# A change to a kernel

A Trainium2 kernel in raw Bass. Each change is traced through the code before it is run; then its result is given, and at the end why.

## The inputs

From the reference program:

~~~python
D_MODEL = 1024
BATCH = 1
SEQ = 1024
DEPTH = 1
NORM_EPS = 1e-6
RWKV_HEAD = 64
RWKV_HEADS = 8
RWKV_DIM = RWKV_HEADS * RWKV_HEAD
DECAY_LORA = 64
ICLR_LORA = 64
GATE_LORA = 160
GN_EPS = 64e-5
MLA_HEADS = 8
Q_LORA = 256
KV_LORA = 128
NOPE_DIM = 64
ROPE_DIM = 32
V_DIM = 64
ROPE_THETA = 10000.0
Q_BLOCK = 128
D_FF = 4 * D_MODEL
RWKV_SIZES = (RWKV_DIM, RWKV_DIM, RWKV_DIM, DECAY_LORA, ICLR_LORA, GATE_LORA)
RWKV_COLS = 3 * RWKV_DIM + DECAY_LORA + ICLR_LORA + GATE_LORA
IN_SIZES = (RWKV_COLS, Q_LORA, KV_LORA, ROPE_DIM, D_MODEL, D_MODEL)
IN_COLS = RWKV_COLS + Q_LORA + KV_LORA + ROPE_DIM + 2 * D_MODEL
kernel_name = 'hybrid_rwkv7_mla_gated_block'
_drawn_inputs = setup_inputs
def setup_inputs(seed: int = 0) -> dict:
    key = jax.random.key(seed)
    ks = jax.random.split(key, 32)
    f32 = jnp.float32
    L = DEPTH
    def nrm(k, shape, scale):
        return jax.random.normal(k, shape, f32) * scale
    def gain(k, shape):
        return 1.0 + 0.05 * jax.random.normal(k, shape, f32)
    return {
        'x': jax.random.normal(ks[0], (BATCH, SEQ, D_MODEL), f32),
        'positions': jnp.broadcast_to(jnp.arange(SEQ, dtype=jnp.int32)[None, :], (BATCH, SEQ)),
        'norm_mix': gain(ks[1], (L, D_MODEL)),
        'w_in': nrm(ks[2], (L, D_MODEL, IN_COLS), D_MODEL ** -0.5),
        'mu_shift': jax.random.uniform(ks[3], (L, RWKV_COLS), f32, 0.0, 1.0),
        'w0': jax.random.uniform(ks[4], (L, RWKV_DIM), f32, -6.0, 1.0),
        'w_up': nrm(ks[5], (L, DECAY_LORA, RWKV_DIM), 0.5 * DECAY_LORA ** -0.5),
        'a0': nrm(ks[6], (L, RWKV_DIM), 0.5),
        'a_up': nrm(ks[7], (L, ICLR_LORA, RWKV_DIM), 0.5 * ICLR_LORA ** -0.5),
        'g_up': nrm(ks[8], (L, GATE_LORA, RWKV_DIM), GATE_LORA ** -0.5),
        'k_k': 0.85 + 0.05 * jax.random.normal(ks[9], (L, RWKV_DIM), f32),
        'k_a': gain(ks[10], (L, RWKV_DIM)),
        'r_k': nrm(ks[11], (L, RWKV_HEADS, RWKV_HEAD), 0.1),
        'ln_w': gain(ks[12], (L, RWKV_DIM)),
        'ln_b': nrm(ks[13], (L, RWKV_DIM), 0.02),
        'w_o_rwkv': nrm(ks[14], (L, RWKV_DIM, D_MODEL), RWKV_DIM ** -0.5),
        'q_norm': gain(ks[15], (L, Q_LORA)),
        'w_uq': nrm(ks[16], (L, Q_LORA, MLA_HEADS * (NOPE_DIM + ROPE_DIM)), Q_LORA ** -0.5),
        'kv_norm': gain(ks[17], (L, KV_LORA)),
        'w_ukv': nrm(ks[18], (L, KV_LORA, MLA_HEADS * (NOPE_DIM + V_DIM)), KV_LORA ** -0.5),
        'w_o_mla': nrm(ks[19], (L, MLA_HEADS * V_DIM, D_MODEL), (MLA_HEADS * V_DIM) ** -0.5),
        'w_out': nrm(ks[20], (L, D_MODEL, D_MODEL), D_MODEL ** -0.5),
        'norm_ffn': gain(ks[21], (L, D_MODEL)),
        'w_ff_up': nrm(ks[22], (L, D_MODEL, D_FF), D_MODEL ** -0.5),
        'w_ff_down': nrm(ks[23], (L, D_FF, D_MODEL), D_FF ** -0.5),
        'norm_final': gain(ks[24], (D_MODEL,)),
    }
def setup_inputs(seed=0):
    import zlib
    import numpy as np
    out = dict(_drawn_inputs(seed))
    spreads = {}
    factors = {'w_up': 7.22,
     'k_k': 29.616,
     'k_a': 3.076,
     'ln_w': 17.054,
     'ln_b': 40.959,
     'q_norm': 8.0,
     'kv_norm': 8.0,
     'norm_ffn': 3.563,
     'r_k': 3.512}
    for name, (base, spread) in spreads.items():
        noise = np.random.default_rng([zlib.crc32(name.encode()), seed]).standard_normal(out[name].shape)
        drawn = base * np.exp(spread * noise) if base else spread * noise
        out[name] = jnp.asarray(drawn.astype(out[name].dtype))
    for name, factor in factors.items():
        out[name] = (out[name] * factor).astype(out[name].dtype)
    return out
~~~

## The kernel

This version passes the check below. Parts that the changes do not touch are left out, as marked.

~~~python
import numpy as np
import concourse.bass as bass
from concourse import mybir
from contextlib import ExitStack
F32, F32R, I32 = mybir.dt.float32, mybir.dt.float32r, mybir.dt.int32
ALU = mybir.AluOpType
ACT = mybir.ActivationFunctionType
AXX = mybir.AxisListType.X
P = 128
T, D, FF = 1024, 1024, 4096
NT, KD, NF = T // P, D // P, FF // P
HALF = 512
NH = 8
RH = 64
RD = NH * RH
RC = RD // P
# ... lines 17 to 23 left out
CH = 64
NC = T // CH
BL = 32
# ... lines 27 to 65 left out
BANKS = (2, 6, 7, 4, 5, 3, 0, 1)
# ... lines 67 to 108 left out
UP_AT = {wp: n for n, wp in enumerate(UP_ORDER)}
# ... lines 110 to 112 left out
for _n, _wp in enumerate(UP_ORDER):
# ... lines 114 to 119 left out
ADDED = {cg: n + 1 for n, cg in enumerate(add_order())}
# ... lines 121 to 137 left out
def program(nc, a, out):
# ... lines 139 to 151 left out
    with ctx:
# ... lines 153 to 201 left out
        tt, zl, xg = place(107.25, ("tt", [P, NT * NH, CH], F32), ("zl", [P, NT * NH, BL], F32), ("xg", [P, NT * NH, BL], F32))
        (mq_even, mq_odd, ysq, lnw, lnb, nat, yc, taw, tat, statebd, state, usb, wv, bonus_odd) = place(
            11, ("mq_even", [P, 3, RC, 3, CH], F32), ("mq_odd", [P, 3, RC, 3, CH], F32), ("ysq", [P, RD], F32),
            ("lnw", [P, RD], F32), ("lnb", [P, RD], F32), ("nat", [P, 3, RC, 4, P], F32), ("yc", [P, 3, RD], F32),
            ("taw", [P, 2, RD], F32), ("tat", [P, 2, 2, RC, CH], F32),
            ("statebd", [P, 4, RC, P], F32), ("state", [P, 2, RC, RH], F32),
            ("usb", [P, 2, RD], F32), ("wv", [P, 2, 256], F32), ("bonus_odd", [P, RD], F32))
        stmp, = place(9.75, ("stmp", [P, RC, RH], F32))
        vT, = place(91, ("vT", [P, NT, RC, P], F32))
        assert top["mq_even"] <= 91 and top["tt"] <= 139.3125 and top["zdif"] == 203.3125
# ... lines 212 to 275 left out
        z_raw = [place(at, (f"z_raw{n}", [P, 2, HALF], F32))[0] for n, at in enumerate((107, 111, 119, 123))]
# ... lines 277 to 290 left out
        ps = [ctx.enter_context(nc.psum_tensor(f"bank{i}", [P, 512], F32)) for i in range(8)]
# ... lines 292 to 382 left out
        s_nat = sem("naturals_evacuated")
        s_pr = [sem(f"products_head{h}") for h in range(2)]
        s_m = [sem(f"products_masked_head{h}") for h in range(2)]
# ... lines 386 to 389 left out
        s_we = sem("mv_evacuated")
        s_twm = sem("solved_mv_product")
        s_tw = sem("solved_mv_evacuated")
        s_tam = sem("solved_a_product")
        s_tat = sem("solved_a_evacuated")
        s_sbd = sem("state_block_diagonal")
        s_um = sem("u_product")
        s_us = sem("u_ready")
# ... lines 398 to 443 left out
                6: Again(s_xst, 32), 7: Again(s_zz, 128)}
        s_ld = [Again(s_x[b], 160) for b in range(2)]
        s_hx01 = (Again(s_or, 16), Again(s_ln, 32))
        s_ys = Again(s_pt, 96)
        s_dh, s_dl = Again(s_pe0, 64), Again(s_pv, 32)
        s_dp = Again(s_qp, 32)
        s_hl = Again(s_v, 128)
        s_hT, s_hTh, s_hTl = Again(s_tr, 2 * KD), Again(s_hi, 2 * KD), Again(s_lo, 2 * KD)
        dch, ach, pch = Chain(sem("dve_chain")), Chain(sem("act_chain")), Chain(sem("pool_chain"))
        x_d = a["x"][0].rearrange("(i p) d -> i p d", p=P)
        win = a["w_in"][0].rearrange("(k p) n -> p k n", p=P)
        def of_half(x, g):
            return x.rearrange("p (w i) -> p w i", w=2)[:, :, 4 * g:4 * g + 4]
        def c_bank(g, c):
            return ((0, 1, 2), (3, 0, 1))[g][c]
        def uq_parts(dst, src):
            heads = src.rearrange("p (h q) -> p h q", q=QH)
            rope = dst[:, 0:2 * 2 * P].rearrange("p (g w h d) -> p g w h d", g=2, w=2, d=ROPE)
            by_group = heads.rearrange("p (g h) q -> p g h q", g=2)
            half = ROPE // 2
            return [(rope[:, :, 0], by_group[:, :, :, NOPE:QH]),
                    (rope[:, :, 1, :, 0:half], by_group[:, :, :, NOPE + half:QH]),
                    (rope[:, :, 1, :, half:ROPE], by_group[:, :, :, NOPE:NOPE + half]),
                    (dst[:, 2 * 2 * P:].rearrange("p (h c) -> p h c", c=NOPE), heads[:, :, 0:NOPE])]
        def y_bank(i):
# ... lines 469 to 474 stand in the diff
            return x.rearrange("p (k t) -> p k t", t=P)
        def tr_bank(i, w):
            return 4 + 2 * (i % 2) + w
        with nc.Block() as block:
            @block.sync
            def _(sp):
                sp.dma_start(posi[0:NT, :], a["positions"][0].rearrange("(i p) -> i p", p=P)).then_inc(s_pos, 16)
                for i in range(4):
                    sp.dma_start(xt[:, i, :], x_d[i]).then_inc(s_x[i], 16)
                sp.dma_start(wc_raw[:], win[:, :, RWKV_COLS:RWKV_COLS + CC]).then_inc(s_wc, 16)
                sp.wait_ge(s_vec, 1)
                for name, rows, w in VROWS[4:]:
                    r0 = VAT[name]
                    src = a["r_k"][0].rearrange("(r q) k -> r (q k)", r=rows) if name == "r_k" else a[name][0].rearrange("(r w) -> r w", w=P)
                    sp.dma_start(vrow[r0:r0 + rows, 0:w], src).then_inc(s_vec, 16)
                for i in range(4, NT):
                    sp.dma_start(xt[:, i, :], x_d[i]).then_inc(s_x[i], 16)
                sp.dma_start(uq_raw[:], a["w_uq"][0].rearrange("(k p) n -> p k n", p=P)).then_inc(s_u, 16)
                sp.dma_start(ukv_raw[:], a["w_ukv"][0]).then_inc(s_u, 16)
                sp.dma_start(wau[0:64, :], a["w_up"][0]).then_inc(s_wau, 16)
                sp.dma_start(wau[64:128, :], a["a_up"][0]).then_inc(s_wau, 16)
                def load_w(w):
                    kind, n = WINDOWS[w]
                    col = n * P + (GATE0 if kind == "g" else 0)
                    sp.dma_start(w_raw[:, w % 2], win[:, :, col:col + P]).then_inc(s_w[w % 2], 16)
                def store_chunk(w):
# ... lines 501 to 508 left out
                    elif n == NRC - 1:
                        sp.wait_ge(s_zl, 2)
                        for q in range(TAIL_STORES):
                            for m, src in enumerate((zhigh[q * TW:(q + 1) * TW, w % 2, 1:TQ + 1], zlow[q * TW:(q + 1) * TW, 0:TQ])):
                                sp.dma_start(gt_dram[m, :, q * TQ:(q + 1) * TQ], src.bitcast(F32)).then_inc(s_spg, 16)
# ... lines 514 to 543 left out
                for w in range(NW + 1):
# ... lines 545 to 563 left out
                    if w == INV_FIRST + 6:
# ... lines 565 to 567 left out
                        for r in range(4):
                            sp.dma_start(tt[BL * r:BL * r + BL, :, BL * (r % 2):BL * (r % 2) + BL],
# ... lines 570 to 602 left out
                sp.wait_ge(s_tam, 1)
# ... lines 604 to 617 left out
                sp.wait_ge(s_tam, 2)
                sp.wait_ge(s_zl, 3)
                sp.dma_start(oraw[:], o_dram[:]).then_inc(s_or, 16)
                sp.wait_ge(s_nat, RC * NT)
                for h in range(2):
                    sp.wait_ge(s_m[h], 2 * NT)
                sp.wait_ge(s_spg, 16 * G_STORES)
                for r, m in enumerate((0, 0, 1)):
# ... lines 626 to 748 left out
            def _(pool):
# ... lines 750 to 769 left out
                for w, sign in enumerate((-1.0, 1.0)):
# ... lines 771 to 804 left out
                for r in (0, CH):
                    for w, kind in enumerate((1, 0, 1)):
# ... lines 807 to 817 left out
                nc.gpsimd.memset(tt[:], 0.0).then_inc(s_z0z, 1)
# ... lines 819 to 840 left out
                def make_bonus(i):
                    pool.wait_ge(s_nat, RC * (i + 1))
                    for c in range(RC):
                        for h in range(2):
                            v0 = slice(h * RH, (h + 1) * RH)
                            ins = nc.gpsimd.tensor_scalar(bonus(i)[:, c * P + h * RH:c * P + (h + 1) * RH], nat[:, i % 3, c, 3, v0],
# ... lines 847 to 857 left out
                for i in range(NT):
# ... lines 859 to 861 left out
                    if i == NT - 1:
                        pool.wait_ge(s_nat, RC * NT)
                        for h in range(2):
                            pool.wait_ge(s_m[h], 2 * NT)
# ... lines 866 to 885 left out
            def _(act):
# ... lines 887 to 906 left out
                for name, rows, w in VROWS[:4]:
                    r0 = VAT[name]
                    if name == "mu_tail":
                        for q in range(TAIL_STORES):
                            act.dma_start(vrow[r0:r0 + rows, q * w:(q + 1) * w],
                                          a["mu_shift"][0:1, RWKV_COLS - w:RWKV_COLS]).then_inc(s_vec, 16)
                        continue
                    src = a["mu_shift"][0, 0:rows * P] if name == "mu" else a[name][0]
                    act.dma_start(vrow[r0:r0 + rows, 0:w], src.rearrange("(r w) -> r w", w=P)).then_inc(s_vec, 16)
# ... lines 916 to 943 left out
                def round_uq(k):
                    for dst, src in uq_parts(uq_hi[:, k, :], uq_raw[:, k, :]):
                        ins = nc.scalar.activation(dst, src, ACT.Copy)
# ... lines 947 to 986 left out
                for n, (kind, g, j) in enumerate(OUTS):
# ... lines 988 to 998 left out
                def evac_fill(n, g, bank, func):
                    act.wait_ge(s_cp, NT + 3 + 2 * n + g)
                    act.wait_ge(s_wcl, KD + 2 + n)
                    nc.scalar.activation(fz[:, g * HALF:(g + 1) * HALF], ps[bank][:], func).then_inc(s_ce, 1)
# ... lines 1003 to 1096 left out
                def evac_l(c):
                    if c:
                        act.wait_ge(s_ls, 48 * c)
                    for h in range(2):
                        act.wait_ge(s_lm, 2 * c + h + 1)
                        src = ps[6 + h][:].rearrange("p (i s) -> p i s", s=CH)
                        for dst, r, s0 in ((lcs, 0, 0), (lcs, BL, BL), (lst[:], BL, 0)):
                            ins = nc.scalar.activation(dst.rearrange("p (i h s) -> p i h s", h=2, s=BL)[r:r + BL, :, h, :],
                                                       src[r:r + BL, :, s0:s0 + BL], ACT.Copy)
# ... lines 1106 to 1110 left out
                def inverse_second(c):
                    act.wait_ge(s_ibm, RC + c + 1)
                    nc.scalar.activation(tt[0:BL, 16 * c:16 * c + 16, BL:CH], ps[4 + c][0:BL, :].rearrange("p (n t) -> p n t", t=BL),
# ... lines 1114 to 1123 left out
                    if w + 1 < NW:
                        round_w(w + 1)
                    if w >= 1 and WINDOWS[w - 1] in (("z", 3 * RC), ("z", NRC - 2), ("z", NRC - 1)):
                        squash(w - 1)
                    for c in range(RC):
                        step = w - r_window(c)
                        if step == 1:
                            sigmoids(c)
                        if step == 2:
                            square_k(c)
                            decays(c)
                        if step == 3:
                            root_k(c)
                        if step == 6:
                            evac_l(c)
                for c in range(RC):
                    inverse_second(c)
                act.wait_ge(s_gs[0], 16 * stored_gates(NW - 1 - (NW - 1) % 2))
                act.wait_ge(s_gs[1], 16 * stored_gates(NW - 1 - NW % 2))
                def nat_evac(i, c):
                    act.wait_ge(s_tn, RC * i + c + 1)
                    if i >= 3:
                        act.wait_ge(s_ym, i - 2)
                        act.wait_ge(s_nv, i - 2)
                    nc.scalar.activation(nat[:, i % 3, c], ps[0][:].rearrange("p (w v) -> p w v", v=P), ACT.Copy).then_inc(s_nat, 1)
# ... lines 1149 to 1165 stand in the diff
                        act.wait_ge(s_ysr, i)
                    nc.scalar.activation(ysq[:], yc[:, i % 3, :], ACT.Square).then_inc(s_ysq, 1)
                def root_y(i):
                    act.wait_ge(s_yv, i + 1)
                    nc.scalar.activation(small[:, 48:56], small[:, 40:48], ACT.Sqrt).then_inc(s_yr, 1)
                def evac_y(i):
                    act.wait_ge(s_ytm, i + 1)
                    nc.scalar.activation(vT[:, i, :, :], ps[yT_bank(i)][:].rearrange("p (c t) -> p c t", t=P), ACT.Copy).then_inc(s_yt, 1)
                def o_high(c):
                    act.wait_ge(s_or, 16)
                    if c == 0:
                        act.wait_ge(s_tam, NT)
                    nc.scalar.activation(oin[0][:, c, :], oraw[:, c, :], ACT.Copy).then_inc(s_wch, 1)
                def round_gup(n):
                    if n == 0:
                        act.wait_ge(s_gup, 64)
                        nc.scalar.activation(gupt_hi[TW:2 * TW, :], gupt_in[TW:2 * TW, :], ACT.Copy).then_inc(s_zh, 1)
                    elif n == 1:
                        nc.scalar.activation(gup0_hi[:], gup0[:, 0:RD - P], ACT.Copy)
                        nc.scalar.activation(gup0_last[:], gup0[:, RD - P:RD], ACT.Copy).then_inc(s_zh, 1)
                    else:
                        nc.scalar.activation(gupt[0:TW, :], gupt_in[0:TW, :], ACT.Copy)
                        nc.scalar.activation(gupt[2 * TW:NS3, :], gupt_in[2 * TW:NS3, :], ACT.Copy).then_inc(s_zh, 1)
                for i in range(-1, NT):
                    j = i + 1
                    if j < NT:
                        nat_evac(j, 0)
                        nat_evac(j, 1)
                        w_evac(j, 0)
                    if i == NT - 1:
                        o_high(0)
                        o_high(1)
                    if i >= 2:
                        square_y(i - 2)
                    if i == NT - 1:
                        o_high(2)
                        o_high(3)
                    if j < NT:
                        nat_evac(j, 2)
# ... lines 1205 to 1217 stand in the diff
                def g_evac(n):
                    act.wait_ge(s_gm, n + 1)
                    c, g = n % RC, n // RC
                    nc.scalar.activation(gT[:, c, g * HALF:(g + 1) * HALF], ps[g_bank(n)][:], ACT.Copy).then_inc(s_ge, 1)
                def round_wo(b, loads, po):
                    act.wait_ge(s_x[0 + b], 16 + loads)
                    if po is not None:
                        act.wait_ge(s_po, po)
                    nc.scalar.activation(wo_hi[:, b], wo_raw[:, b], ACT.Copy).then_inc(s_uh, 1)
                def merged_hi(n, m0, halves=(0, 1)):
                    for g in halves:
                        act.wait_ge(s_mt, m0 + (g + 1))
                        act.wait_ge(s_ctl, 6 + 2 * RC)
                        nc.scalar.activation(mg[0][:, bass.ds(n, 1), g * HALF:(g + 1) * HALF], mtmp[:, g, :], ACT.Copy).then_inc(s_mgh, 1)
                def gated_high(g, c):
                    act.wait_ge(s_yg, RC * g + c + 1)
                    sl = slice(g * HALF, (g + 1) * HALF)
                    nc.scalar.activation(kt(yin[0][:, c, sl]), vT[:, 4 * g:4 * g + 4, c, :], ACT.Copy).then_inc(s_cth, 1)
                act.wait_ge(s_gup, 128)
                nc.scalar.activation(sg_r[:], sg_in[:], ACT.Copy)
                nc.scalar.activation(sgt_r[0:NS3, :], sgt_in[0:NS3, :], ACT.Copy).then_inc(s_zh, 1)
                round_wo(0, 32, None)
                g_evac(0)
                square_y(NT - 2)
                g_evac(1)
# ... lines 1243 to 1310 left out
                def rows_high(i):
                    if i < 4:
                        sl = slice(i * P, (i + 1) * P)
                        for w, raw in ((0, b11r), (1, b21r)):
                            act.wait_ge(*s_hT(2 * i + w + 1))
                            src = kt(ps[tr_bank(i, w)][:])
                            nc.scalar.activation(hT[0][:, 4 * w:4 * w + 4, sl], src, ACT.Copy).then_inc(s_hTh.sem, 1)
                            nc.scalar.activation(raw[:, :, sl], src, ACT.Copy).then_inc(s_raw.sem, 1)
# ... lines 1319 to 1333 left out
                def round_up(n):
                    w, g = UP_ORDER[n]
                    if w == "A22":
                        act.wait_ge(*s_ub[g % 2](16 * (g // 2 + 1)))
                        src = up_b[g % 2][:, 4:8, :]
                    elif w in wsum:
                        act.wait_ge(*s_ws(4 * g + ("S1", "S2", "S3", "S4").index(w) + 1))
                        src = wsum[w][:]
                    else:
                        act.wait_ge(*s_ua[g % 2](16 * (g // 2 + 1)))
                        src = up_a[g % 2][:, 0:4, :] if w == "A11" else up_a[g % 2][:, 4:8, :]
# ... lines 1345 to 1353 left out
                    nc.scalar.activation(split[up_place(w, g)][0][:], src, ACT.Copy).then_inc(s_uph.sem, 1)
# ... lines 1355 to 1359 left out
                def squared(n, dst, src):
                    nc.scalar.activation(dst, src, ACT.Relu).then_inc(s_fr, 1)
# ... lines 1362 to 1473 left out
            def _(dve):
# ... lines 1475 to 1554 left out
                for k in range(2):
                    dve.wait_ge(s_uh, k + 1)
                    for (dst, src), (hi, _) in zip(uq_parts(uq_lo[:, k, :], uq_raw[:, k, :]), uq_parts(uq_hi[:, k, :], uq_raw[:, k, :])):
                        ins = nc.vector.tensor_tensor(dst, src, hi.bitcast(F32), ALU.subtract)
# ... lines 1559 to 1593 left out
                for n, (kind, g, j) in enumerate(OUTS):
                    sl, bank = slice(g * HALF, (g + 1) * HALF), ps[BANKS[n % 8]]
# ... lines 1596 to 1598 left out
                    if kind == "x":
                        if 2 * g + j:
                            dve.wait_ge(s_rs, 2 * g + j)
                        nc.vector.tensor_tensor(rp_cos[:], bank[:], cosT[:, sl], ALU.mult).then_inc(s_qd, 1)
                    elif kind == "rot":
                        nc.vector.tensor_tensor(rp_sin[:], bank[:], sinT[:, sl], ALU.mult).then_inc(s_qd, 1)
                    elif kind == "v":
                        nc.vector.tensor_copy(vm[:, j, :], bank[:]).then_inc(s_qd, 1)
                    else:
                        nc.vector.tensor_copy((qT if kind == "q" else kT)[0:NOPE, 2 * j + 1, sl], bank[NOPE:P, :]).then_inc(s_qd, 1)
# ... lines 1609 to 1669 left out
                def shift(w):
                    n, slot = WINDOWS[w][1], w % 2
                    to = (ar[:, n, 1, :] if n < RC else zk[:, n - RC, :] if n < 2 * RC else zw[:] if n == 3 * RC else zdif[:])
# ... lines 1673 to 1688 left out
                    nc.vector.scalar_tensor_tensor(to, zdif[:], vcol[:, VAT["mu"] + n:VAT["mu"] + n + 1],
# ... lines 1690 to 1736 left out
                def evac_l(c):
                    if c:
                        dve.wait_ge(s_ls, 48 * c)
                    for h in range(2):
                        dve.wait_ge(s_lm, 2 * c + h + 1)
                        src = ps[6 + h][:].rearrange("p (i s) -> p i s", s=CH)
                        for dst, r, s0 in ((lcs, CH, 0), (lcs, CH + BL, BL), (lst[:], CH + BL, 0)):
                            ins = nc.vector.tensor_copy(dst.rearrange("p (i h s) -> p i h s", h=2, s=BL)[r:r + BL, :, h, :],
                                                        src[r:r + BL, :, s0:s0 + BL])
# ... lines 1746 to 1750 left out
                def inverse_second(c):
                    dve.wait_ge(s_ibm, RC + c + 1)
                    nc.vector.tensor_copy(tt[CH:CH + BL, 16 * c:16 * c + 16, BL:CH],
                                          ps[4 + c][CH:CH + BL, :].rearrange("p (n t) -> p n t", t=BL)).then_inc(s_ibd, 1)
                def invert(r0, r1):
# ... lines 1756 to 1758 left out
                    for r in range(r0, r1):
                        cols, rows = r + 1, BL - 1 - r
                        shape = [P, 2, cols, rows]
                        prod = xprod[:, :, 0:cols * rows].rearrange("p b (s t) -> p b s t", t=rows)
# ... lines 1763 to 1804 left out
                            take_bonus(c)
                        if step == 6:
                            evac_l(c)
                    if w == r_window(RC - 1) + 7:
                        spread_bonus()
                    if w >= 1 and WINDOWS[w - 1][0] == "z" and WINDOWS[w - 1][1] > 3 * RC:
                        late_low(w - 1)
                    if 0 <= w - INV_FIRST < 5:
                        invert(*INV_ROUNDS[w - INV_FIRST:w - INV_FIRST + 2])
                    if w == NW:
                        for c in range(RC):
                            inverse_first(c)
                for c in range(RC):
                    inverse_second(c)
                def mask(i, hs):
                    for h in range(2):
                        dve.wait_ge(s_pr[h], 2 * i + hs + 1)
                        if i >= 3:
                            dve.wait_ge(s_ym, i - 2)
                        nc.vector.tensor_tensor(mq[h][:, i % 3, 2 * hs:2 * hs + 2].rearrange("p c w t -> p c (w t)"),
                                                ps[1 + h][:, 0:384].rearrange("p (c q) -> p c q", c=2),
                                                cm3.unsqueeze(1).to_broadcast([P, 2, 3 * CH]), ALU.mult).then_inc(s_m[h], 1)
                def u_add(n):
                    i, r = n // 2, CH * (n % 2)
                    dve.wait_ge(s_um, n + 1)
                    dve.wait_ge(s_tw, 2 * (i + 1))
# ... lines 1831 to 1839 stand in the diff
                    dch(dve, nc.vector.tensor_tensor(stmp[:], ps[5][:, 256:512].rearrange("p (c v) -> p c v", v=RH),
                                                     state[:, n % 2], ALU.add))
                    if n >= 2:
                        dve.wait_ge(s_sbd, n - 1)
                    nc.vector.tensor_tensor(state[:, (n + 1) % 2], stmp[:], lam[:, :, n:n + 1].to_broadcast([P, RC, RH]),
                                            ALU.mult).then_inc(s_st, 1)
                def y_center(i):
                    dve.wait_ge(s_ym, i + 1)
                    y3 = ps[y_bank(i)][:].rearrange("p (h v) -> p h v", v=RH)
                    dch(dve, nc.vector.tensor_reduce(small[:, 32:40], y3, AXX, ALU.add))
                    dch(dve, nc.vector.tensor_scalar(small[:, 32:40], small[:, 32:40], 1.0 / RH, None, ALU.mult))
                    if i >= 3:
                        dve.wait_ge(s_ytm, i - 2)
                    nc.vector.tensor_tensor(yc[:, i % 3, :].rearrange("p (h v) -> p h v", v=RH), y3,
                                            small[:, 32:40].unsqueeze(2).to_broadcast([P, NH, RH]), ALU.subtract).then_inc(s_yc, 1)
                def y_var(i):
                    dve.wait_ge(s_ysq, i + 1)
                    nc.vector.tensor_reduce(small[:, 56:64], ysq[:].rearrange("p (h v) -> p h v", v=RH), AXX, ALU.add).then_inc(s_ysr, 1)
                    dve.wait_ge(s_ysr, i + 1)
                    nc.vector.tensor_scalar(small[:, 40:48], small[:, 56:64], 1.0 / RH, GN_EPS, ALU.mult, ALU.add).then_inc(s_yv, 1)
                def y_scale(i):
                    dve.wait_ge(s_yr, i + 1)
                    inv_root(small[:, 64:72], small[:, 48:56], small[:, 40:48], small[:, 72:80])
                    y = yc[:, i % 3, :].rearrange("p (h v) -> p h v", v=RH)
                    nc.vector.tensor_tensor(y, y, small[:, 64:72].unsqueeze(2).to_broadcast([P, NH, RH]), ALU.mult).then_inc(s_yn, 1)
# ... lines 1865 to 2141 left out
                def down_add(q, t):
                    n = down_adds(q - 1) + t * len(DOWN[q][4])
                    for rows, cols, sign in DOWN[q][4]:
                        h = hacc[:, 4 * rows + t, cols * HALF:(cols + 1) * HALF]
# ... lines 2146 to 2261 left out
            def _(pe):
# ... lines 2263 to 2277 left out
                def project_c(i, k0=0, k1=KD):
# ... lines 2279 to 2281 left out
                    for k in range(k0, k1):
# ... lines 2283 to 2285 left out
                        for m, (st, mv) in enumerate(((uT[0], wc_hi), (uT[1], wc_hi), (uT[0], wc_lo))):
# ... lines 2287 to 2290 left out
                def tables():
                    pe.wait_ge(s_tb, 1)
                    for n in range(TABLES):
                        src = (cosn[:].rearrange("p i h j -> p i (h j)"), sinn[:].rearrange("p i h w j -> p i (h w j)"))[n // 2]
                        for j in range(4):
                            ins = nc.tensor.transpose(ps[n][:, j * P:(j + 1) * P], src[:, 4 * (n % 2) + j, :], ident[:])
# ... lines 2297 to 2310 left out
                def first_gate(g):
                    pe.wait_ge(s_wcl, KD + 1)
                    for k in range(KD):
                        for m, (st, mv) in enumerate(((ew_hi, uT[0]), (ew_lo, uT[0]), (ew_hi, uT[1]))):
# ... lines 2315 to 2324 left out
                def project(n):
                    kind, g, j = OUTS[n]
                    bank = ps[BANKS[n % 8]]
# ... lines 2328 to 2347 left out
                    for m, (st, mv) in enumerate(terms):
                        ins = nc.tensor.matmul(bank[:], st, mv, start=(m == 0), stop=(m == len(terms) - 1))
# ... lines 2350 to 2414 left out
                def fill(bank, g, j0, j1):
                    for j in range(j0, j1):
                        k = j // 3
                        st, mv = ((fw_hi, uT[0]), (fw_lo, uT[0]), (fw_hi, uT[1]))[j % 3]
                        ins = nc.tensor.matmul(ps[bank][:], st[:, k, :], mv[:, k, g * HALF:(g + 1) * HALF],
# ... lines 2420 to 2460 left out
                def half_chunk(w, g):
# ... lines 2462 to 2472 left out
                    for k in range(KD):
                        for m, (st, mv) in enumerate(((w_hi, uT[0]), (w_lo, uT[0]), (w_hi, uT[1]))):
# ... lines 2475 to 2510 left out
                def l_products(c):
# ... lines 2512 to 2514 left out
                    for i in range(NT):
                        for h, m in ((0, 0), (1, 1), (0, 1), (1, 0)):
                            rows, tok = slice(64 * h, 64 * h + 64), slice(i * P + CH * m, i * P + CH * m + CH)
                            ins = nc.tensor.matmul(ps[6 + h][CH * m:CH * m + CH, i * CH:(i + 1) * CH], ar[rows, c, 0, tok], bT[rows, c, tok],
# ... lines 2519 to 2521 left out
                def inverse_first():
                    pe.wait_ge(s_zz, 16 * 8)
                    pe.wait_ge(*s_bn(1))
                    for n in range(NT * NH):
                        for m in range(2):
                            rows = slice(CH * m, CH * m + CH)
                            ins = nc.tensor.matmul(ps[4 + n // 16][CH * m:CH * m + BL, (n % 16) * BL:(n % 16 + 1) * BL],
                                                   zl[rows, n, :], tt[rows, n, BL:CH], start=True, stop=True)
                        if n % 16 == 15:
                            ins.then_inc(s_ibm, 1)
                def inverse_second():
                    for n in range(NT * NH):
# ... lines 2534 to 2536 left out
                        for m in range(2):
                            rows = slice(CH * m, CH * m + CH)
                            ins = nc.tensor.matmul(ps[4 + n // 16][CH * m:CH * m + BL, (n % 16) * BL:(n % 16 + 1) * BL],
                                                   zl[rows, n, :], xg[rows, n, :], start=True, stop=True)
# ... lines 2541 to 2544 left out
                    for c in range(RC):
                        step = w - r_window(c)
                        if step == 1:
                            pre(c)
                        if step == 3:
                            k_squares(c)
                        if step == 6:
                            l_products(c)
                    half_chunk(w, 0)
                    if w == r_window(RC - 1) + 6:
                        transpose_bonus()
                    for c in range(RC):
                        if w - r_window(c) == 5:
                            bonus_sums(c)
                    if w == NW - 1:
                        inverse_first()
                    half_chunk(w, 1)
                inverse_second()
                tiles = ((0, 0), (1, 1), (0, 1), (1, 0))
                def naturals(i, c):
                    tok = slice(i * P, (i + 1) * P)
                    if i or c:
                        pe.wait_ge(s_nat, RC * i + c)
                    if i == NT // 2 and c == 0:
                        pe.wait_ge(s_v, 32 * RC)
                    for w, src in enumerate((ar[:, c, 0, tok], bT[:, c, tok], zk[:, c, tok], vT[:, i, c, :])):
                        ins = nc.tensor.transpose(ps[0][:, w * P:(w + 1) * P], src, ident[:])
                    ins.then_inc(s_tn, 1)
                def products(i, hs):
                    for h in range(2):
                        if i or hs:
                            pe.wait_ge(s_m[h], 2 * i + hs)
                    for q in range(2):
                        c = 2 * hs + q
                        for h, m in tiles:
                            rows, tok = slice(64 * h, 64 * h + 64), slice(i * P + CH * m, i * P + CH * m + CH)
                            nc.tensor.matmul(ps[1 + h][CH * m:CH * m + CH, q * 192:q * 192 + CH], bT[rows, c, tok], ar[rows, c, 1, tok],
                                             start=True, stop=True)
                        for h, m in tiles:
                            rows, tok = slice(64 * h, 64 * h + 64), slice(i * P + CH * m, i * P + CH * m + CH)
                            ins = nc.tensor.matmul(ps[1 + h][CH * m:CH * m + CH, q * 192 + CH:q * 192 + 3 * CH], zk[rows, c, tok],
                                                   ar[rows, c, :, tok], start=True, stop=True)
                            if q == 1 and m == 1 - h:
                                ins.then_inc(s_pr[h], 1)
                def mv(i, hs):
                    pe.wait_ge(s_nat, RC * i + 2 * hs + 2)
                    for h in range(2):
                        pe.wait_ge(s_m[h], 2 * i + hs + 1)
                    if i or hs:
                        pe.wait_ge(s_tw, 2 * i + hs)
                    for q in range(2):
# ... lines 2596 to 2602 stand in the diff
                def solve_mv(i, hs):
                    pe.wait_ge(s_we, 2 * i + hs + 1)
                    for q in range(2):
# ... lines 2606 to 2630 stand in the diff
                    for c in range(RC):
                        for h in range(2):
                            rows = slice(64 * h, 64 * h + 64)
                            ins = nc.tensor.matmul(ps[5 + h][CH * m:CH * m + CH, c * RH:(c + 1) * RH], tat[rows, i % 2, m, c, :],
                                                   state[rows, n % 2, c, :], start=True, stop=True)
                    ins.then_inc(s_um, 1)
                def state_product(n):
                    i, r = n // 2, CH * (n % 2)
                    pe.wait_ge(s_us, n + 1)
                    for c in range(RC):
                        for w in range(2):
                            for h in range(2):
                                o = ps[5][64 * h:64 * h + 64, 256 + c * RH:256 + (c + 1) * RH]
                                v0 = slice(h * RH, (h + 1) * RH)
                                if w == 0:
                                    nc.tensor.matmul(o, nat[r:r + CH, i % 3, c, 2, v0], nat[r:r + CH, i % 3, c, 3, v0],
                                                     start=True, stop=False)
                                else:
                                    ins = nc.tensor.matmul(o, nat[r:r + CH, i % 3, c, 1, v0],
                                                           usb[r:r + CH, i % 2, c * P + h * RH:c * P + (h + 1) * RH],
                                                           start=False, stop=True)
                    ins.then_inc(s_sm, 1)
                def y_product(i, c0, c1):
                    yb = ps[y_bank(i)]
                    if c0 == 0:
                        pe.wait_ge(s_us, 2 * i + 2)
# ... lines 2657 to 2666 left out
                    for c in range(c0, c1):
                        for w in range(2):
                            for h in range(2):
                                o = slice(c * P + h * RH, c * P + (h + 1) * RH)
                                for r in (0, CH):
                                    moved = usb[r:r + CH, i % 2, o] if w else nat[r:r + CH, i % 3, c, 3, h * RH:(h + 1) * RH]
# ... lines 2673 to 2676 left out
                def transpose_y(i):
# ... lines 2678 to 2682 left out
                    else:
                        pe.wait_ge(s_yt, i - 1)
                        pe.wait_ge(s_nat, RC * NT)
                        for h in range(2):
                            pe.wait_ge(s_m[h], 2 * NT)
                    for c in range(RC):
                        ins = nc.tensor.transpose(ps[yT_bank(i)][:, c * P:(c + 1) * P], yc[:, i % 3, c * P:(c + 1) * P], ident[:])
                    ins.then_inc(s_ytm, 1)
                pe.wait_ge(s_v, 16 * RC)
                pe.wait_ge(s_ze, 2 * NW)
                for i in range(-1, NT - 1):
                    j = i + 1
                    if i >= 0:
                        u_product(2 * i)
                    if j < NT:
                        naturals(j, 0)
                        products(j, 0)
                    if 0 <= i:
                        state_product(2 * i)
                    if j < NT:
                        naturals(j, 1)
                        products(j, 1)
                        mv(j, 0)
                    if i >= 0:
                        u_product(2 * i + 1)
                    if j < NT:
                        naturals(j, 2)
                    if i >= 3:
                        transpose_y(i - 3)
                    if j < NT:
# ... lines 2713 to 2718 stand in the diff
                    if j < NT:
                        naturals(j, 3)
                    if i >= 1:
# ... lines 2722 to 2728 stand in the diff
                        solve_mv(j, 1)
                u_product(2 * NT - 2)
                state_product(2 * NT - 2)
                y_product(NT - 2, 0, 2)
                u_product(2 * NT - 1)
                y_product(NT - 2, 2, RC)
                transpose_y(NT - 4)
                y_product(NT - 1, 0, RC)
                pe.wait_ge(s_zh, 6)
                pe.wait_ge(s_zl, 4)
                for n in range(2 * RC):
                    c, sl = n % RC, slice((n // RC) * HALF, (n // RC + 1) * HALF)
                    hi = gup0_hi[:, c * P:(c + 1) * P] if c < RC - 1 else gup0_last[:]
                    lo = gup0_lo[:, c * P:(c + 1) * P]
                    if n == RC:
                        transpose_y(NT - 3)
                    if n >= 4:
                        pe.wait_ge(s_ge, n - 3)
                    nc.tensor.matmul(ps[g_bank(n)][:], hi, sg_r[:, 0, sl], start=True, stop=False)
                    nc.tensor.matmul(ps[g_bank(n)][:], lo, sg_r[:, 0, sl], start=False, stop=False)
                    nc.tensor.matmul(ps[g_bank(n)][:], hi, sg_r[:, 1, sl], start=False, stop=False)
                    nc.tensor.matmul(ps[g_bank(n)][:], gupt[0:NS3, c * P:(c + 1) * P], sgt_r[0:NS3, sl],
                                     start=False, stop=True).then_inc(s_gm, 1)
                def branch(b, g, w, first=None):
                    src, sl = (yin, oin)[w], slice(g * HALF, (g + 1) * HALF)
                    for k in range(RC):
                        if first is not None:
                            pe.wait_ge(s_ctl, 6 + RC * first + k + 1)
                        for m, (st, mv_) in enumerate(((wo_hi, src[0]), (wo_lo, src[0]), (wo_hi, src[1]))):
# ... lines 2758 to 2830 left out
                def product(w, n, bank, place=None):
                    hi, lo = split[place or w]
                    pe.wait_ge(*s_upl(n + 1))
                    for k in range(4):
                        for m, (st, mv_) in enumerate(((hi, moving[w][0]), (lo, moving[w][0]), (hi, moving[w][1]))):
                            ins = nc.tensor.matmul(ps[bank][:], st[:, k, :], mv_[:, k, :], start=(k == 0 and m == 0), stop=(k == 3 and m == 2))
                    ins.then_inc(s_f, 1)
                def pair(g, par, n, first, more, rows=None):
# ... lines 2839 to 2842 left out
                    if rows is not None:
                        pe.wait_ge(*s_hTl(rows))
# ... lines 2845 to 2887 left out
                def step(q, b, splits, done, start, stop, tiles):
                    pe.wait_ge(*s_dl(splits))
                    for t in tiles:
                        for w in range(2):
                            x = [p[b][:, w, t * P:(t + 1) * P] for p in (x_hi, x_lo)]
                            y = [p[:, done + w, :] for p in ylast] if len(tiles) == 3 else [p[b][:, w, :] for p in (y_hi, y_lo)]
                            for m, (st, mv_) in enumerate(((x[0], y[0]), (x[1], y[0]), (x[0], y[1]))):
# ... lines 2895 to 2917 left out
                for g in range(NG):
                    x = [p[:, g // 4, (g % 4) * P:(g % 4 + 1) * P] for p in xlast]
                    y = [p[:, g, :] for p in ylast]
                    for m, (st, mv_) in enumerate(((x[0], y[0]), (x[1], y[0]), (x[0], y[1]))):
# ... lines 2922 to 2939 left out
~~~

## The check

Each version is built for the chip and then run in the instruction-level simulator with its race detector on. The run must end, and the outputs must be finite and agree with the reference within bounds. A version can fail by a data race, a semaphore race, a deadlock, NaN or inf, wrong values, a read of memory that it has not written, or a refusal by the build. The simulator fills memory that was never written with NaN and refuses most reads of bytes that still belong to an earlier tile.

## Change 1, to the kernel above

~~~diff
--- before.py
+++ after.py
@@ -469,6 +469,10 @@
             return 6 if i == NT - 1 else 7
         def g_bank(n):
             return (1, 3, 4, 5)[n % 4]
+        def turned(h, m):
+            return slice(CH * (m ^ h), CH * (m ^ h) + CH)
+        def by_pair(x):
+            return x.rearrange("p (q h v) -> p q h v", h=2, v=RH)
         def yT_bank(i):
             return 7 if i < NT - 4 else 2 * (i % 2)
         def kt(x):
@@ -1149,17 +1153,28 @@
                 def w_evac(i, hs):
                     n = 2 * i + hs
                     act.wait_ge(s_wm, n + 1)
-                    nc.scalar.activation(wv[:, n % 2, :], ps[3][:, 0:256], ACT.Copy).then_inc(s_we, 1)
+                    to = by_pair(wv[:, n % 2, :])
+                    src = [ps[3 + h][:, 0:P].rearrange("p (q v) -> p q v", v=RH) for h in range(2)]
+                    nc.scalar.activation(to[:, :, 0], src[0], ACT.Copy)
+                    for m in range(2):
+                        ins = nc.scalar.activation(to[turned(0, m), :, 1], src[1][turned(1, m)], ACT.Copy)
+                    ins.then_inc(s_we, 1)
                 def tw_evac(i, hs):
                     n = 2 * i + hs
                     act.wait_ge(s_twm, n + 1)
                     if i >= 2:
                         act.wait_ge(s_us, 2 * (i - 1))
-                    nc.scalar.activation(taw[:, i % 2, hs * 256:(hs + 1) * 256], ps[3][:, 256:512], ACT.Copy).then_inc(s_tw, 1)
-                def tat_evac(i):
-                    act.wait_ge(s_tam, i + 1)
-                    for m, src in enumerate((ps[4][:, 0:256], ps[6][:, 256:512])):
-                        nc.scalar.activation(tat[:, i % 2, m], src.rearrange("p (c t) -> p c t", t=CH), ACT.Copy).then_inc(s_tat, 1)
+                    for h in range(2):
+                        ins = nc.scalar.activation(by_pair(taw[:, i % 2, hs * 256:(hs + 1) * 256])[:, :, h],
+                                                   ps[3 + h][:, P:2 * P].rearrange("p (q v) -> p q v", v=RH), ACT.Copy)
+                    ins.then_inc(s_tw, 1)
+                def tat_evac(i, hs):
+                    act.wait_ge(s_tam, 2 * i + hs + 1)
+                    if i >= 2:
+                        act.wait_ge(s_us, 2 * (i - 1))
+                    for m in range(2):
+                        nc.scalar.activation(tat[:, i % 2, m, 2 * hs:2 * hs + 2], ps[1 + m][:, 384:512].rearrange("p (c t) -> p c t", t=CH),
+                                             ACT.Copy).then_inc(s_tat, 1)
                 def square_y(i):
                     act.wait_ge(s_yc, i + 1)
                     if i:
@@ -1205,13 +1220,14 @@
                     if i >= 3:
                         evac_y(i - 3)
                     if j < NT:
+                        tat_evac(j, 0)
                         tw_evac(j, 0)
                     if i >= 2:
                         root_y(i - 2)
                     if j < NT:
                         nat_evac(j, 3)
                         w_evac(j, 1)
-                        tat_evac(j)
+                        tat_evac(j, 1)
                         tw_evac(j, 1)
                     if 0 <= i < 3:
                         round_gup(i)
@@ -1831,9 +1847,8 @@
                     if i >= 2:
                         dve.wait_ge(s_ym, i - 1)
                     for h in range(2):
-                        head = lambda x: x.rearrange("p (c h v) -> p c h v", h=2, v=RH)[r:r + CH, :, h, :]
-                        ins = nc.vector.tensor_tensor(head(usb[:, i % 2, :]), ps[5 + h][r:r + CH, 0:256].rearrange("p (c v) -> p c v", v=RH),
-                                                      head(taw[:, i % 2, :]), ALU.add)
+                        ins = nc.vector.tensor_tensor(by_pair(usb[:, i % 2, :])[r:r + CH, :, h], ps[5 + h][r:r + CH, 0:256].rearrange("p (c v) -> p c v", v=RH),
+                                                      by_pair(taw[:, i % 2, :])[turned(h, n % 2), :, h], ALU.add)
                     ins.then_inc(s_us, 1)
                 def state_update(n):
                     dve.wait_ge(s_sm, n + 1)
@@ -2596,7 +2611,7 @@
                         for h in range(2):
                             for m in range(2):
                                 rows = slice(CH * m, CH * m + CH)
-                                ins = nc.tensor.matmul(ps[3][rows, (2 * q + h) * RH:(2 * q + h + 1) * RH],
+                                ins = nc.tensor.matmul(ps[3 + h][turned(h, m), q * RH:(q + 1) * RH],
                                                        mq[h][rows, i % 3, 2 * hs + q, 1, :],
                                                        nat[rows, i % 3, 2 * hs + q, 3, h * RH:(h + 1) * RH], start=True, stop=True)
                     ins.then_inc(s_wm, 1)
@@ -2606,25 +2621,23 @@
                         for h in range(2):
                             for m in range(2):
                                 rows, v0 = slice(CH * m, CH * m + CH), (2 * q + h) * RH
-                                ins = nc.tensor.matmul(ps[3][rows, 256 + v0:256 + v0 + RH], tt[rows, 16 * (2 * hs + q) + 2 * i + h, :],
+                                ins = nc.tensor.matmul(ps[3 + h][turned(h, m), P + q * RH:P + (q + 1) * RH], tt[rows, 16 * (2 * hs + q) + 2 * i + h, :],
                                                        wv[rows, (2 * i + hs) % 2, v0:v0 + RH], start=True, stop=True)
                     ins.then_inc(s_twm, 1)
-                def solve_a(i):
-                    pe.wait_ge(s_nat, RC * (i + 1))
-                    if i:
-                        pe.wait_ge(s_tat, 2 * i)
-                        pe.wait_ge(s_us, 2 * i)
-                    for c in range(RC):
+                def solve_a(i, hs):
+                    pe.wait_ge(s_nat, RC * i + 2 * hs + 2)
+                    if i or hs:
+                        pe.wait_ge(s_tat, 2 * (2 * i + hs))
+                    for c in (2 * hs, 2 * hs + 1):
                         for m, h in tiles:
-                            rows = slice(CH * m, CH * m + CH)
-                            bank, o = ((4, 0), (6, 256))[m]
-                            ins = nc.tensor.matmul(ps[bank][64 * h:64 * h + 64, o + c * CH:o + (c + 1) * CH],
+                            rows, o = slice(CH * m, CH * m + CH), 384 + (c % 2) * CH
+                            ins = nc.tensor.matmul(ps[1 + m][64 * h:64 * h + 64, o:o + CH],
                                                    nat[rows, i % 3, c, 0, h * RH:(h + 1) * RH], tt[rows, 16 * c + 2 * i + h, :],
                                                    start=True, stop=True)
                     ins.then_inc(s_tam, 1)
                 def u_product(n):
                     i, m = n // 2, n % 2
-                    pe.wait_ge(s_tat, 2 * (i + 1))
+                    pe.wait_ge(s_tat, 4 * (i + 1))
                     pe.wait_ge(s_st, n + 1)
                     if n:
                         pe.wait_ge(s_us, n)
@@ -2713,6 +2726,7 @@
                         if j == 0:
                             pe.wait_ge(s_iba, RC + RC)
                             pe.wait_ge(s_ibd, RC + RC)
+                        solve_a(j, 0)
                         solve_mv(j, 0)
                     if i >= 0 and j < NT:
                         state_product(2 * i + 1)
@@ -2722,7 +2736,7 @@
                         y_product(i - 1, 0, 3)
                     if j < NT:
                         mv(j, 1)
-                        solve_a(j)
+                        solve_a(j, 1)
                     if i >= 1:
                         y_product(i - 1, 3, RC)
                     if j < NT:
~~~

### Trace

1. Diff in order.
- Helpers `turned(h, m)` (rows 0:64 or 64:128, by m xor h) and `by_pair` are new.
- `w_evac`: reads banks 3 and 4 columns 0:128, writes `wv`, one `s_we` increment.
- `tw_evac`: banks 3 and 4 columns 128:256 into `taw`, one `s_tw`.
- `tat_evac(i, hs)`: banks 1 and 2 columns 384:512 into `tat`, two `s_tat` per half, with a new `s_us` wait.
- ACT loop: `tat_evac(j, 0)` before `tw_evac(j, 0)`; `tat_evac(j, 1)` later.
- `u_add`: `taw` is read at `turned(h, n % 2)`.
- `mv` and `solve_mv`: output to `ps[3 + h][turned(h, m)]`.
- `solve_a(i, hs)`: output to `ps[1 + m]` columns 384:512; waits changed. `u_product` waits `s_tat` 4(i+1).
- PE loop: `solve_a(j, 0)` before `solve_mv(j, 0)`, `solve_a(j, 1)` after `mv(j, 1)`.

2. Layout of the MV path. For h=1, m=0, `mv` contracts rows 0:64 and writes bank 4 rows 64:128. `w_evac` copies `src[1][turned(1,0)]`, rows 64:128, to `to[turned(0,0), :, 1]`, rows 0:64. Both sides are [64, 2, 64]. For h=0 all 128 rows copy straight. `wv` is thus natural again, and `solve_mv` reads `wv[rows, ..., v0:v0+RH]` with v0=(2q+h)*64, which matches `by_pair`. The values agree.

3. `taw`. For h=1, m=0 the product lands on rows 64:128, and `tw_evac` keeps them there. `u_add(0)` has r=0 and reads `turned(1, 0)`, rows 64:128; `u_add(1)` reads rows 0:64. Is a shifted input legal on the vector engine? The other tensor input is PSUM `ps[5+h]`, so there are not two SBUF inputs in different quadrants. The hang condition needs two SBUF tensor inputs. Legal.

4. `tat`. Column block c%2 in bank 1+m; half hs holds c=2hs, 2hs+1, written to `tat[:, i%2, m, 2hs:2hs+2]`. 128 columns give [P,2,64] on both sides. `s_tat` rises by 4 per i, so `4 * (i + 1)` covers both halves. Slot reuse: `tat_evac(2, 0)` waits `s_us` 2, meaning `u_add(1)` is done, hence `u_product(1)`, the last reader of slot 0. That replaces the removed `s_us` wait in `solve_a` for this purpose.

5. Banks 3 and 4. `mv(0,0)` writes both; `solve_mv(0,0)` waits `s_we` 1, which increments on the last of three ACT instructions in a strict FIFO. `mv(0,1)` waits `s_tw` 1. Bank 4 was also the output of the last `inverse_second`; its readers sit on ACT and DVE ahead of the evacuations and masks. `mv(0,0)` runs before the `s_iba`/`s_ibd` waits, but it does wait `s_nat` 2 and `s_m[h]` 1, which come from instructions queued behind those reads on both engines. This is ordered through FIFO completion.

6. Banks 1 and 2, the reads by ACT. After `solve_a(0,0)`, `tat_evac(0,0)` reads both. The next PE write there is `solve_a(0,1)`, which waits `s_tat` 2: closed. After `tat_evac(0,1)`, the next writer is `products(1,0)`, preceded on PE by `u_product(0)` with `s_tat` 4: closed. At the end `u_product(14)` waits `s_tat` 32 before the gate matmuls use bank 1 and before `transpose_y(5)` uses bank 2.

7. Banks 1 and 2, the reads by DVE. `mask(i, hs)` reads `ps[1 + h][:, 0:384]` on all 128 partitions. PE order for j=0 is `products(0,0)`, `products(0,1)`, `mv(0,0)`, `naturals(0,2)`, then `solve_a(0,0)`. Is `mask(0,1)` finished before `solve_a(0,0)` writes columns 384:512 of the same banks?
- `products(0,1)` waits `s_m[h]` 1, i.e. `mask(0,0)`.
- `mv(0,0)` waits `s_m[h]` 2*0+0+1 = 1, again `mask(0,0)`.
- `naturals(0,2)` waits `s_nat` 2, an ACT count.
- `s_iba` 8 and `s_ibd` 8 come from the inverse, queued on ACT and DVE ahead of the evacuations and masks.
- `solve_a(0,0)` waits only `s_nat` 2; for i=hs=0 there is no `s_tat` wait.
None demands `s_m[h]` 2. `mask(0,1)` starts only after `s_pr[h]` 2, raised by `products(0,1)` just before, so it can be reading while `solve_a(0,0)` writes.

8. The columns are disjoint (0:384 against 384:512), so do they conflict? The Trainium skill (PSUM) states that TensorE writing and VectorE reading one bank and 32-partition quadrant together raises PSUM_COLLISION even at disjoint columns. The mask covers every quadrant, and `solve_a` writes rows 0:64 and 64:128 of both banks. This is a bank conflict.

9. Middle trip, j=4, i=3. `mv(4,0)` waits `s_m` 9; `u_product(7)` waits `s_st` 8 and `s_us` 7; `solve_a(4,0)` waits `s_nat` 18 and `s_tat` 16. `mask(4,1)` raises `s_m` to 10. The DVE main loop is left out, so whether `s_st` 8 would imply it is not decided here; `transpose_y(0)` has unprinted waits too. The j=0 trip has none of these, so it does not depend on them. Last trip, j=7: `mv(7,0)` waits `s_m` 15, while the mask in question raises 16. The first wait for the second mask is in `mv(j,1)`, after `solve_a(j,0)`; hence `solve_a(j,1)` is closed on this point.

10. ACT side of the same place: `tat_evac(0,0)` reads banks 1 and 2 and waits `s_tam` 1 only. That count carries no `mask(0,1)` either, so an ACT read beside the DVE read of one bank is also unordered.

11. Other `s_tam` users. It now counts to 16. `o_high(0)` waits 8 but is queued on ACT after `tat_evac(7,1)`, which waits 16: closed. The sync queue waits `s_tam` 1 and 2, which now arrive with the two halves of i=0. What the first guards is left out, and the placement of `oraw` is too, so no verdict is drawn.

12. Deadlock. ACT does `w_evac(j,0)`, `nat_evac(j,2)`, `tat_evac(j,0)`, `tw_evac(j,0)`; PE does `mv(j,0)`, `naturals(j,2)`, `solve_a(j,0)`, `solve_mv(j,0)`. The orders match. Second halves: `naturals(j,3)`, `mv(j,1)`, `solve_a(j,1)`, `solve_mv(j,1)` against `nat_evac(j,3)`, `w_evac(j,1)`, `tat_evac(j,1)`, `tw_evac(j,1)`. The added `s_us` 2(j-1) wait concerns the previous trip's chain. No cycle among the printed lines.

13. Weighing. Layout, counts and slot reuse hold. The one fault the printed lines establish is the missing order between `mask(0,1)` on DVE and `solve_a(0,0)` on PE, in banks 1 and 2, met on the first trip. The remaining doubt is whether the detector judges by bank or only by overlapping bytes. The forecast is a data race of the PSUM bank kind.

Verdict before the run: it fails with a data race (chance of passing: 14 in 100).

### Result

The version failed with a data race.

~~~text
PsumBankConflict: PSUM bank conflict (core 0): DVE READ(bank1) and the earlier PE WRITE(bank1) both use PSUM bank 1, partitions 0-31, and nothing orders them: the earlier instruction is PE instruction #3106 and engine DVE is only synchronized with PE instructions through #3092.
Prior Instruction I-11688 :  PE Matmult wait:S[naturals_evacuated]>=2 out=[dt.float32@bank1_set+384:[[512, 64], [1, 64]]] in=[dt.float32@tt_set:[[4096, 64], [1, 64]], dt.float32@nat_set:[[6144, 64], [1, 64]]] start_tensor_calc=True stop_tensor_calc=True tile_size=(64, 64) tile_position=(0, 0) 
Current Instruction I-5413 : DVE TensorTensor wait:S[products_head0]>=2 out=[dt.float32@mq_even_set+384:[[2304, 128], [1, 384]]] in=[dt.float32@bank1_set:[[512, 128], [1, 384]], dt.float32@cmask_set:[[512, 128], [0, 2], [1, 192]]] op=AluOpType.mult  update:S[products_masked_head0]++1
~~~

## Trying a fix

Step 7 found it: the DVE READ of bank1 is `mask(0, 1)` (products_head0 2), the PE WRITE is `solve_a(0, 0)`, waiting only naturals_evacuated 2. `solve_a` needs `s_m[h]` 2i+2, which also covers step 10. Step 11's halved `s_tam` counts are restored to 2 and 4.

~~~diff
--- before.py
+++ after.py
@@ -605,5 +605,5 @@
                 sp.wait_ge(s_gs[1], 16 * stored_gates(NW - 1 - NW % 2))
                 load_v(NT // 2, NT)
-                sp.wait_ge(s_tam, 1)
+                sp.wait_ge(s_tam, 2)
                 sp.dma_start(lnw[:], a["ln_w"][0:1, :].partition_broadcast(P)).then_inc(s_ln, 16)
                 sp.dma_start(lnb[:], a["ln_b"][0:1, :].partition_broadcast(P)).then_inc(s_ln, 16)
@@ -620,5 +620,5 @@
                 for r in range(3):
                     sp.dma_start(gupt_in[r * TW:(r + 1) * TW, :], a["g_up"][0][P:LORA_G, :]).then_inc(s_gup, 16)
-                sp.wait_ge(s_tam, 2)
+                sp.wait_ge(s_tam, 4)
                 sp.wait_ge(s_zl, 3)
                 sp.dma_start(oraw[:], o_dram[:]).then_inc(s_or, 16)
@@ -2626,4 +2626,6 @@
                     ins.then_inc(s_twm, 1)
                 def solve_a(i, hs):
+                    for h in range(2):
+                        pe.wait_ge(s_m[h], 2 * i + 2)
                     pe.wait_ge(s_nat, RC * i + 2 * hs + 2)
                     if i or hs:
~~~

Both masks must finish before `solve_a(j, 0)` writes banks 1 and 2, and `tat_evac` follows through `s_tam`. `products(j, 1)` comes earlier on PE, so its mask can start; a deadlock arises only if the left-out DVE loop puts that mask behind `state_update(2i+1)`, which is unlikely. The sync counts 2 and 4 are reached where 1 and 2 were before the change. A fault hidden in left-out lines remains the main doubt. Chance of passing: 80 in 100.

The patched version passed the check.

The run confirms the patched version as a whole, which was not run on a chip. The `s_m` wait cures the fault and gives up the overlap of `solve_a(j, 0)` with the second mask; at hs = 1 it repeats `mv(j, 1)`, so a guard on `hs == 0` would do. No run shows the two `s_tam` hunks to be needed. "Step 11's halved `s_tam` counts": the count doubled, to 16. The deadlock's "only if" is false and rests on left-out lines: other late PE increments could block too.

## Why change 1 failed

The deciding rule is in the message and in the Trainium skill's PSUM page: one bank and quadrant, two engines, disjoint columns included. Before the change, `solve_a` wrote banks 4 and 6, away from the mask's banks, and ran after `mv(j, 1)`, which waits `s_m[h]` >= 2i + 2. That page reports an error status and mostly wrong reader data on trn2, so a chip whose accesses overlap in time would be harmed.

On a chip: not run.

The trace in hindsight. The forecast was right. Steps 7 and 8 decided it and hold: step 7 gave the exact pair and step 8 the rule. The result settles step 13's doubt: the check objects by bank, although the columns are disjoint.

One phrase is too narrow: step 13 calls the pair the one fault that the printed lines establish, but step 10 had already shown a second unordered pair from printed lines, `tat_evac(0, 0)` beside the mask read. It is absent from the patched version, where `s_tam` follows a PE wait on `s_m[h]` >= 2.

Step 6's closure, `s_tat` 4 before `products(1, 0)`, holds on recount through `u_product(0)`. Steps 9 and 11 left points open on omitted lines; the verdict did not rest on them. The patched version also changes the two sync waits of step 11, so its pass does not tell whether the waits at 1 and 2 were safe.

To carry over. When a matmul's output moves into spare columns of a bank that another engine reads or writes, find the wait that orders it after that engine's latest access to the same bank and quadrants, whichever columns that access touches. When the call is also moved earlier, recount which waits still stand before it, starting with the first trip.
